# A change to a kernel

A Trainium2 kernel in raw Bass. Each change is traced through the code before it is run; then its result is given, and at the end why.

## The inputs

From the reference program:

~~~python
D_MODEL = 1024
BATCH = 1
SEQ = 256
DEPTH = 4
DEC_BATCH = 8
DEC_SEQ = 8
PAST_LEN = 2048
PAGE_SIZE = 128
N_MIXERS = 4
EPS = 1e-6
CHUNK = 128
D_A = D_MODEL
A_GROUPS = 8
A_GDIM = D_A // A_GROUPS
POOL_WINDOWS = (2, 4, 8, 16)
POOL_GROUPS = len(POOL_WINDOWS)
POOL_GDIM = D_MODEL // POOL_GROUPS
POOL_BUF = max(POOL_WINDOWS) - 1
D_C = D_MODEL
CONV_WIDTH = 31
CONV_BUF = CONV_WIDTH - 1
GDN_HEADS = 8
GDN_DK = 128
GDN_DV = 128
GDN_CONV = 4
GDN_BUF = GDN_CONV - 1
GDN_QKV = GDN_HEADS * (2 * GDN_DK + GDN_DV)
GDN_CHUNK = 64
D_FF = 2816
FFN_CONV = 3
FFN_BUF = FFN_CONV - 1
N_A = (DEPTH + 3) // 4
N_B = (DEPTH + 2) // 4
N_C = (DEPTH + 1) // 4
N_D = DEPTH // 4
kernel_name = 'hybrid_chunkmlp_pool_conformer_gdn_step'
F32 = jnp.float32
~~~

The reference program's inputs, by name, type and shape:

~~~text
x_prompt: float32 [1, 256, 1024]
x_sample: float32 [8, 8, 1024]
state_pool: float32 [1, 8, 15, 1024]
state_conv: float32 [1, 8, 30, 1024]
state_gdn_conv: float32 [1, 8, 3, 3072]
state_gdn_S: float32 [1, 8, 8, 128, 128]
state_ffn_conv: float32 [4, 8, 2, 2816]
norm_mix_g: float32 [4, 1024]
norm_ffn_g: float32 [4, 1024]
norm_final_g: float32 [1024]
a_w_in: float32 [1, 1024, 2048]
a_b_in: float32 [1, 2048]
a_ln_g: float32 [1, 1024]
a_ln_b: float32 [1, 1024]
a_w_s: float32 [1, 8, 128, 128]
a_b_s: float32 [1, 8, 128]
a_w_out: float32 [1, 1024, 1024]
b_w_grp: float32 [1, 4, 256, 256]
b_scale: float32 [1, 1024]
c_w_pw1: float32 [1, 1024, 2048]
c_b_pw1: float32 [1, 2048]
c_w_dw: float32 [1, 31, 1024]
c_b_dw: float32 [1, 1024]
c_ln_g: float32 [1, 1024]
c_ln_b: float32 [1, 1024]
c_w_pw2: float32 [1, 1024, 1024]
c_b_pw2: float32 [1, 1024]
d_w_qkv: float32 [1, 1024, 3072]
d_w_conv: float32 [1, 4, 3072]
d_w_ab: float32 [1, 1024, 16]
d_dt_bias: float32 [1, 8]
d_a_log: float32 [1, 8]
d_w_g: float32 [1, 1024, 1024]
d_o_norm_g: float32 [1, 128]
d_w_out: float32 [1, 1024, 1024]
f_w_up: float32 [4, 1024, 5632]
f_w_dw: float32 [4, 3, 2816]
f_b_dw: float32 [4, 2816]
f_w_down: float32 [4, 2816, 1024]
~~~

## The kernel

This version passes the check below. Parts that the changes do not touch are left out, as marked.

~~~python
from contextlib import ExitStack
import concourse.bass as bass
from concourse import mybir
F32 = mybir.dt.float32
F32R = mybir.dt.float32r
ACT = mybir.ActivationFunctionType
ALU = mybir.AluOpType
P = 128
D = 1024
KT = D // P
SEQ, NB, DEC = 256, 8, 8
NT = SEQ + NB * DEC
DEPTH = 4
DFF = 2816
FT = DFF // P
# ... lines 16 to 18 left out
ARENA = 10984
CONVW = 31
PETAPS = 14
POOLW = (2, 4, 8, 16)
CHUNK = 64
CHUNKS = SEQ // CHUNK
TW = 3 * P
# ... lines 26 to 29 left out
FW, PW, CW, QW = padded(2), padded(15), padded(30), padded(3)
def _columns():
    at, out = 0, {}
# ... lines 33 to 38 left out
COL, NCOL = _columns()
# ... lines 40 to 47 left out
START, _u = {}, 0
for _n, _l, _c, _w in PHASES:
    START[_n, _l] = _u
    _u += _c
UNITS = _u
def cols_of(u):
    for n, l, c, w in PHASES:
        if START[n, l] <= u < START[n, l] + c:
            return w or down_cols(u - START[n, l])
    return 0
# ... lines 58 to 63 stand in the diff
    return h + SEQ
class Steps:
    def __init__(self, eng, sem):
        self.eng, self.sem, self.n, self.off = eng, sem, 0, 0
    def mark(self, ins):
        ins.then_inc(self.sem, 1)
        self.n += 1
    def wait(self, but=0):
        self.eng.wait_ge(self.sem, self.off + (self.n - but))
    def enter(self, b, first, per):
        self.at, self.per = self.n, per
        self.off = b * per
        self.n -= first * per
    def leave(self, first, count):
        self.n += first * self.per
        assert self.n - self.at == self.per, (self.n - self.at, self.per)
        self.n += (count - 1) * self.per
        self.off = 0
def trunk_kernel(nc, t, out, layers=DEPTH):
    ctx = ExitStack()
    with ctx:
        def sb(name, shape, dt=F32):
            return ctx.enter_context(nc.sbuf_tensor(name, shape, dt))
        def sem(name):
            return ctx.enter_context(nc.semaphore(name))
        bank = [ctx.enter_context(nc.psum_tensor(f"bank{i}", [P, 512], F32)) for i in range(8)]
        acc = bank[:4]
        stat = bank[4]
        mixb = bank[5:8]
        raw = [sb(f"raw{i}", [P, UNIT]) for i in range(SLOTS)]
        whi = [sb(f"whi{i}", [P, UNIT], F32R) for i in range(SLOTS)]
# ... lines 95 to 100 stand in the diff
        Hh_spare = nc.alloc_sbuf_tensor_at("Hh_spare", [P, spare], F32, offset=nc.sbuf_base - 4 * spare)
        Hl = sb("Hl", [P, FT * NT], F32R)
        Hl_spare = nc.alloc_sbuf_tensor_at("Hl_spare", [P, spare], F32, offset=nc.sbuf_base - 4 * spare)
        par = sb("par", [P, NCOL])
        R = sb("R", [P, NT])
        sd = sb("sd", [P, NT])
        ssq = sb("ssq", [P, NT])
        sq = [sb(f"sq{i}", [P, TW]) for i in range(2)]
        hbuf = [sb(f"hbuf{i}", [P, NT]) for i in range(2)]
        tmp = [sb(f"tmp{i}", [P, NT]) for i in range(2)]
        tmb = [sb(f"tmb{i}", [P, NT]) for i in range(2)]
# ... lines 112 to 116 left out
        ones = sb("ones", [P, P])
        ident = sb("ident", [P, P])
        eps = sb("eps", [P, 1])
        M = sb("M", [P, ARENA])
        raw_full = [sem(f"raw_full{i}") for i in range(SLOTS)]
        hi_ready, lo_ready, unit_done = sem("hi_ready"), sem("lo_ready"), sem("unit_done")
        half_ready = sem("half_ready")
        evac = sem("psum_evacuated")
        g_hi, g_ready = sem("g_hi"), sem("g_ready")
        sq_ready, ssq_ready = sem("sq_ready"), sem("ssq_ready")
        stat_done, std_ready = sem("stat_done"), sem("std_ready")
        h_mid, h_hi, h_ready = sem("h_mid"), sem("h_hi"), sem("h_ready")
# ... lines 129 to 131 left out
        consts = sem("consts")
        dve_steps = sem("dve_steps")
        ln_sum, ln_stat, ln_std = sem("ln_sum"), sem("ln_stat"), sem("ln_std")
        gelu_done = sem("gelu_done")
        v_ready, vT_done, vtok_ready, mixed = sem("v_ready"), sem("vT_done"), sem("vtok_ready"), sem("mixed")
# ... lines 137 to 142 stand in the diff
        conv_taps, tanh_ready, silu_ready = sem("conv_taps"), sem("tanh_ready"), sem("silu_ready")
        l2sq_ready, l2sums = sem("l2sq_ready"), sem("l2sums")
        qk_ready, qk_hist, qk_tail = sem("qk_ready"), sem("qk_history"), sem("qk_tail")
# ... lines 146 to 156 left out
        y_ready, y_stored, fout, stored = sem("y_ready"), sem("y_stored"), sem("fout"), sem("stored")
        def col(name, i=0):
            at = COL[name] + i if isinstance(i, int) else i + COL[name]
            return par[:, at:at + 1] if isinstance(at, int) else par[:, bass.ds(at, 1)]
        def tile_of(buf, m, width=NT):
            return buf[:, m * width:(m + 1) * width] if isinstance(m, int) else buf[:, bass.ds(m * width, width)]
        def prompt(ap):
            return ap[:, 0:SEQ]
        def sample(ap, b=NB):
            return ap[:, SEQ:NT].rearrange("p (b t) -> p b t", b=b)
        def in_pad(ap, h, first, n):
            at = padded_at(h)
            return ap[:, at:at + NB * (h + DEC)].rearrange("p (b t) -> p b t", b=NB)[:, :, first:first + n]
        def tails(ap, h):
            return ap[:, SEQ - DEC:SEQ - DEC + (NB + 1) * (h + DEC)].rearrange("p (b t) -> p b t", b=NB + 1)[:, :, DEC:DEC + h]
        V3, U3 = M[:, 0:KT * NT], M[:, KT * NT:2 * KT * NT]
        at = 2 * KT * NT
        wsT = M[:, at:at + 1024]
# ... lines 175 to 184 stand in the diff
        diag = [M[:, 7296 + i * PETAPS * P:7296 + (i + 1) * PETAPS * P] for i in range(2)]
        room = [[M, 0, ARENA], [Hh_spare, 0, spare], [Hl_spare, 0, spare]]
# ... lines 187 to 205 left out
        VN = two(CHUNKS * P)
# ... lines 207 to 218 left out
        ftq = [stat[:, 0:QW], mixb[1][:, 0:QW]]
# ... lines 220 to 222 left out
        zeroed = [a[:, NT:TW] for a in (kh + vf)] + VN + VNs + [G1, RW, sq[0][:, NT:TW], sq[1][:, NT:TW]] \
            + [f[:, 0:3] for f in fpad]
# ... lines 225 to 231 stand in the diff
            return ap.rearrange("p (n t) -> p n t", n=3)
        def bcast(ap, n, w):
            return ap.rearrange("p (n t) -> p n t", n=1).to_broadcast([P, n, w])
        def sampled(ap, n=DEC):
            return ap.rearrange("p (b t) -> p b t", b=NB)
# ... lines 237 to 240 left out
        NORMS = 2 * layers
# ... lines 242 to 244 left out
        def _(sp):
            sp.dma_start(par[:, :], t["par"]).then_inc(par_in, 16)
            sp.dma_start(X[:, :], t["x"]).then_inc(x_in, 16)
# ... lines 248 to 302 left out
            for name, l, n, w in phases:
# ... lines 304 to 340 left out
                if name == "f_up" and l == 2:
# ... lines 342 to 345 left out
                    for m in range(KT):
                        z = tile_of(zpad, m, CW)
                        sp.dma_start(out["conv_p"][m], z[:, SEQ:SEQ + 30]).then_inc(stored, 16)
                        sp.dma_start(out["conv_s"][m], in_pad(z, 30, DEC, 30)).then_inc(stored, 16)
# ... lines 350 to 355 left out
                if name == "f_up":
                    if l == 0:
                        sp.wait_ge(unit_done, START["f_up", 0] + 1)
                        sp.dma_start(out["chunk_v"], V3.rearrange("p (m t) -> p m t", t=NT)[:, :, 128:NT])\
                            .then_inc(stored, 16)
                        if layers > 1:
# ... lines 362 to 368 stand in the diff
                            for m in range(KT):
                                sp.dma_start(in_pad(tile_of(zpad, m, CW), 30, 0, 30), t["c_st"][m])\
                                    .then_inc(conv_in, 16)
                if name == "f_down":
                    sp.wait_ge(tail_ready, (l + 1) * FT)
                    sp.dma_start(out["ffn"][l], fnew[:, 0:FT * 18]).then_inc(fout, 16)
            for m in range(KT):
                sp.wait_ge(y_ready, m + 1)
                sp.dma_start(out["y"][:, m * NT:(m + 1) * NT], tile_of(X, m)).then_inc(y_stored, 16)
            sp.wait_ge(y_stored, 16 * KT)
            sp.wait_ge(fout, 16 * layers)
            sp.wait_ge(stored, 16 * (1, 2, 18, GDN_STORED)[layers - 1])
        @block.gpsimd
        def _(pool):
            pool.memset(ones[:, :], 1.0).then_inc(consts, 1)
            pool.memset(eps[:, :], EPS).then_inc(consts, 1)
            pool.memset(ident[:, :], 0.0).then_inc(consts, 1)
            pool.wait_ge(consts, 3)
            pool.affine_select(out=ident[:, :], in_=ident[:, :], compare_op=ALU.not_equal, fill=1.0,
                               base=0, pattern=[[-1, P]], channel_multiplier=1).then_inc(consts, 1)
            for i in range(2):
                pool.memset(fpad[i][:, :], 0.0).then_inc(consts, 1)
            def split_lo(u, k, w):
                pool.wait_ge(hi_ready, u + 1)
                if not isinstance(u, int) or u >= SLOTS:
                    pool.wait_ge(unit_done, u - (SLOTS - 1))
                half = w // P // 2 * P
                pool.tensor_tensor(wlo[k][:, 0:half], raw[k][:, 0:half], whi[k][:, 0:half].bitcast(F32),
                                   ALU.subtract).then_inc(half_ready, 1)
                pool.tensor_tensor(wlo[k][:, half:w], raw[k][:, half:w], whi[k][:, half:w].bitcast(F32),
                                   ALU.subtract).then_inc(lo_ready, 1)
# ... lines 400 to 411 left out
            def gdn_pair(b):
# ... lines 413 to 427 left out
                for x in range(2):
                    h = b * 2 + x
                    pool.wait_ge(sv_done, h + 1)
                    last = sampled(eg[x][:, SEQ:NT])[:, :, DEC - 1:DEC].to_broadcast([P, NB, P])
                    pool.tensor_tensor(sampled(SS[x]), sampled(SS[x]), last, ALU.mult).then_inc(sdec_ready, 1)
                for x in range(2):
                    h = b * 2 + x
                    pool.wait_ge(vns_ready, h + 1)
# ... lines 436 to 441 stand in the diff
                    for k in range(4):
                        split_lo(k, k, w)
                    first = 1
                    pool.wait_ge(mix_in, 48)
                    for ap, width in ((wsT, 128), (wbd, 64)):
                        v = ap.rearrange("p (g i) -> p g i", i=width)
                        pool.affine_select(out=v, in_=v, compare_op=ALU.is_ge, fill=0.0, base=0,
                                           pattern=[[0, KT], [1, width]], channel_multiplier=-1)\
                            .then_inc(consts, 1)
                if name == "d_out":
                    first = 1
                if name == "d_vg":
# ... lines 454 to 458 left out
                    continue
                if name == "c_pw1":
                    pool.wait_ge(par_in, 16)
                    conv_body(0)
# ... lines 463 to 468 stand in the diff
                if name == "d_ab":
                    pool.wait_ge(stored, 16 * 18)
# ... lines 471 to 482 stand in the diff
            def unit(u, k, hh, hl, dst, tiles, start=True, stop=True, ready=None):
                pe.wait_ge(hi_ready, u + 1)
                pe.wait_ge(half_ready, u + 1)
                for n, kt in enumerate(tiles):
                    if n == len(tiles) // 2:
                        pe.wait_ge(lo_ready, u + 1)
                    if ready:
                        pe.wait_ge(ready[0], ready[1] + kt + 1)
                    h, lo = tile_of(hh, kt), tile_of(hl, kt)
                    wh, wl = whi[k][:, n * P:(n + 1) * P], wlo[k][:, n * P:(n + 1) * P]
                    nc.tensor.matmul(dst, wh, h, start=start and n == 0, stop=False)
                    nc.tensor.matmul(dst, wh, lo, start=False, stop=False)
                    ins = nc.tensor.matmul(dst, wl, h, start=False, stop=stop and n == len(tiles) - 1)
                ins.then_inc(unit_done, 1)
            def in_unit(u, k, ready=None):
                if not isinstance(u, int) or u > 2:
                    pe.wait_ge(evac, u - 2)
                unit(u, k, Gh, Gl, acc[k][:, 0:NT], range(KT), ready=ready)
            def norm_stat(e):
                pe.wait_ge(ssq_ready, KT * (e + 1))
                if e == 0:
                    pe.wait_ge(consts, 1)
                nc.tensor.matmul(stat[:, 0:NT], ones[:, :], ssq[:, :], start=True, stop=True).then_inc(stat_done, 1)
            def ln_stat_sum(n):
                pe.wait_ge(ln_sum, n)
# ... lines 508 to 514 stand in the diff
            def more_bodies(name, l, first, end):
                u0 = START[name, l]
                with pe.Fori(first, end) as b:
                    for k in range(4):
                        in_unit(b * 4 + (u0 + k), k)
            def out_phase(name, l, tiles_of):
                u0, h0 = START[name, l], htile(l, False)
                for m in range(KT):
                    pe.wait_ge(evac, u0 + m - 2)
                    unit(u0 + m, m % 4, Hh, Hl, acc[m % 4][:, 0:NT], tiles_of(m), ready=(h_ready, h0))
            def down_phase(l):
                u0, h0 = START["f_down", l], htile(l, True)
                def out_tile(u, i, free, ready=None):
                    pe.wait_ge(evac, free)
                    for q, (a, z) in enumerate(PARTS):
# ... lines 530 to 539 stand in the diff
                down_phase(l)
            first_body("a_in", 0, 0)
            for k in range(4):
                in_unit(4 + k, k)
            in_unit(8, 0)
            in_unit(9, 1)
# ... lines 546 to 551 left out
            pe.wait_ge(consts, 8)
            def v_transposes(g):
# ... lines 554 to 556 left out
                v, dst = tile_of(V3, g), mixb[g % 2]
                nc.tensor.transpose(dst[:, 0:128], v[:, 0:128], ident[:, :])
                nc.tensor.transpose(dst[:, 128:256], v[:, 128:256], ident[:, :])
                nc.tensor.transpose(dst[0:64, 256:384], v[:, 256:320], ident[:, :]).then_inc(vT_done, 1)
            def position_mix(g):
# ... lines 562 to 564 left out
                vt, w, dst = vtok[g % 2], wsT[:, g * 128:(g + 1) * 128], mixb[2]
# ... lines 566 to 571 left out
                if g + 1 < KT:
                    v_transposes(g + 1)
                position_mix(g)
# ... lines 575 to 582 stand in the diff
                def conv_taps_of(m, i):
                    pe.wait_ge(z_ready, m + 1)
                    pe.wait_ge(diag_ready, m + 1)
                    if not isinstance(m, int) or m >= 2:
                        pe.wait_ge(conv_read, m - 1)
                    z, at = tile_of(zpad, m, CW), padded_at(30)
                    zs = z[:, at:at + NB * 38].rearrange("p (b t) -> p b t", b=NB)
                    for part in range(2):
                        for n in range(PETAPS):
                            k = DVETAPS + n
                            src = zs[:, :, k:k + DEC] if part else z[:, k:k + SEQ]
                            dst = sample(mixb[i]) if part else prompt(mixb[i])
# ... lines 595 to 601 stand in the diff
                in_unit(u0 + 3, 3)
                conv_taps_of(0, 0)
                with pe.Fori(1, 4) as b:
# ... lines 605 to 611 left out
                out_phase("c_pw2", 2, lambda m: range(KT))
                ffn(2)
            if layers > 3:
# ... lines 615 to 621 stand in the diff
                    pe.wait_ge(l2sq_ready, n + 1)
                    for c in range(3):
                        at = n + 16 * c
                        dst = mixb[0][:, at:at + 1] if isinstance(at, int) else mixb[0][:, bass.ds(at, 1)]
                        ins = nc.tensor.matmul(dst, sq[i][:, c * P:(c + 1) * P], ones[:, 0:1], start=True, stop=True)
                    ins.then_inc(l2sums, 1)
                def turn(dst, src, n=3, w=P):
                    for c in range(n):
                        ins = nc.tensor.transpose(dst[0:w, c * P:(c + 1) * P], src[:, c * w:(c + 1) * w], ident[:, :])
                    return ins
                u0 = START["d_qk", 3]
                for k in range(4):
                    in_unit(u0 + k, k)
                    if k == 0:
                        pe.wait_ge(ab_v, G_READY)
                        turn(mixb[1], G1).then_inc(ab_t, 1)
# ... lines 638 to 778 left out
        def _(act):
            def split_hi(u, full, k, w):
# ... lines 781 to 783 left out
                nc.scalar.activation(whi[k][:, 0:w], raw[k][:, 0:w], ACT.Copy).then_inc(hi_ready, 1)
            def ahead(u0, b, k, w, body=4):
                s = (k + 2) % 4
                if isinstance(b, int):
                    u = u0 + body * b + k + 2
                    if u < LAST:
                        split_hi(u, 16 * (u // 4 + 1), s, cols_of(u))
                else:
                    split_hi(b * body + (u0 + k + 2), b * (4 * body) + 16 * ((u0 + k + 2) // 4 + 1), s,
                             w or down_cols(k + 2))
# ... lines 794 to 796 left out
            def hidden_hi(t_, kt, i):
                act.wait_ge(h_mid, t_ + 1)
                separate(kt)
                nc.scalar.activation(tile_of(Hh, kt), hbuf[i][:, :], ACT.Copy).then_inc(h_hi, 1)
            def residual(e, m, i, x_ready, value):
                act.wait_ge(x_ready, value)
# ... lines 803 to 809 stand in the diff
            def std(done, value, ready):
                act.wait_ge(done, value)
                nc.scalar.activation(sd[:, :], stat[:, 0:NT], ACT.Sqrt, scale=1.0 / D,
                                     bias=eps[:, 0:1]).then_inc(ready, 1)
            def history(j, i):
                nc.scalar.activation(in_pad(fpad[i], 2, 0, 2), tile_of(fst, j, 16).rearrange("p (b t) -> p b t", b=NB),
                                     ACT.Copy).then_inc(hist_ready, 1)
            def gate_hi(t_, kt, i):
                act.wait_ge(h_mid, t_ + 1)
                separate(kt)
                nc.scalar.activation(tile_of(Hh, kt), mixb[i][:, 0:NT], ACT.Copy).then_inc(h_hi, 1)
            def up_body(l, b, first=False, last=False):
                u0, h0 = START["f_up", l], htile(l, True)
                for i in range(2):
# ... lines 824 to 832 left out
                    nc.scalar.activation(mixb[i][:, 0:FW - 2], mixb[i][:, 0:FW - 2], ACT.Silu,
                                         bias=col("f", j * 4 + (l * FT * 4 + 3))).then_inc(sil_ready, 1)
                    new = tile_of(fnew, j, 18).rearrange("p (b t) -> p b t", b=NB + 1)
                    nc.scalar.activation(new, tails(fpad[i], 2), ACT.Copy).then_inc(tail_ready, 1)
                    if not last:
                        history(j + 2, i)
            def down_body(l, b):
                u0 = START["f_down", l]
                for i in range(2):
# ... lines 842 to 847 stand in the diff
                history(1, 1)
                up_body(l, 0, True)
                with act.Fori(1, 10) as b:
                    up_body(l, b)
# ... lines 852 to 857 stand in the diff
            def out_phase(name, l, split=0):
                u0 = START[name, l]
                for m in range(KT):
                    if m >= split:
                        ahead(u0, 0, m, 0)
                    residual(2 * l + 1, m, m % 2, evac, u0 + m + 1)
            act.wait_ge(par_in, 16)
            act.wait_ge(consts, 2)
# ... lines 866 to 869 left out
            for n in range(16):
# ... lines 871 to 873 left out
                act.wait_ge(evac, n + 1)
                nc.scalar.activation(tile_of(V3 if n < 8 else U3, n % 8), tmp[n % 2][:, :],
                                     ACT.Gelu_apprx_tanh, bias=col("a_b", (8 + n) % 16)).then_inc(gelu_done, 1)
            std(ln_stat, 2, ln_std)
            for g in range(KT):
# ... lines 879 to 882 left out
                nc.scalar.activation(vtok[g % 2][0:64, 256:384], mixb[g % 2][0:64, 256:384], ACT.Copy)\
                    .then_inc(vtok_ready, 1)
                if g >= 1:
                    hidden_hi(g - 1, g - 1, (g - 1) % 2)
            hidden_hi(7, 7, 1)
# ... lines 888 to 897 stand in the diff
                def glu_body(b, first=False):
                    for i in range(2):
                        m = b * 2 + i
                        ahead(u0, b, 2 * i, UNIT)
                        if first and i == 0:
                            std(stat_done, 5, std_ready)
                        ahead(u0, b, 2 * i + 1, UNIT)
                        act.wait_ge(evac, b * 4 + (u0 + 2 * i + 2))
                        separate(m)
                        nc.scalar.activation(tmb[i][:, :], tmb[i][:, :], ACT.Sigmoid,
                                             bias=col("c_b1", m * 2 + 1)).then_inc(sig_ready, 1)
# ... lines 909 to 913 left out
                for m in range(KT):
                    h0 = htile(2, False)
# ... lines 916 to 922 left out
            if layers > 3:
# ... lines 924 to 992 left out
                def gdn_pair(b):
# ... lines 994 to 1017 left out
                    for x in range(2):
                        act.wait_ge(osum_done, b * 2 + (x + 1))
                        nc.scalar.activation(sq[x][:, 0:NT], bank[4 * x + 2][:, 0:NT], ACT.Sqrt, scale=1.0 / P,
                                             bias=eps[:, 0:1]).then_inc(osd_ready, 1)
# ... lines 1022 to 1027 left out
                act.wait_ge(stored, 16 * GDN_STORED)
# ... lines 1029 to 1031 left out
        def _(dve):
            S = Steps(dve, dve_steps)
            vec = nc.vector
            def hidden_lo(t_, kt, i):
                dve.wait_ge(h_hi, t_ + 1)
# ... lines 1037 to 1043 stand in the diff
                                             op1=ALU.subtract).then_inc(g_ready, 1)
                dve.wait_ge(sq_ready, m + (e * KT + 1))
                if first:
                    vec.tensor_copy(ssq[:, :], sq[i][:, 0:NT]).then_inc(ssq_ready, 1)
                else:
                    dve.wait_ge(ssq_ready, m + e * KT)
                    vec.tensor_tensor(ssq[:, :], ssq[:, :], sq[i][:, 0:NT], ALU.add).then_inc(ssq_ready, 1)
            def factor(ready, value):
                dve.wait_ge(ready, value)
                S.mark(vec.reciprocal(R[:, :], sd[:, :]))
                S.wait()
            def gate_lo(t_, kt, i):
                dve.wait_ge(h_hi, t_ + 1)
                vec.tensor_tensor(tile_of(Hl, kt), mixb[i][:, 0:NT], tile_of(Hh, kt).bitcast(F32),
                                  ALU.subtract).then_inc(h_ready, 1)
# ... lines 1059 to 1083 left out
                u0, h0 = START["f_up", l], htile(l, True)
# ... lines 1085 to 1097 left out
            def down_body(l, b, first=False):
                u0 = START["f_down", l]
                for i in range(2):
                    m = b * 2 + i
                    dve.wait_ge(unit_done, b * 8 + (u0 + 4 * i + 4))
                    vec.tensor_tensor(tile_of(X, m), acc[i][:, 0:NT], tile_of(X, m), ALU.add).then_inc(evac, 4)
                    residual(2 * l + 2, m, i, first and i == 0)
# ... lines 1105 to 1117 left out
            def out_phase(name, l, add):
                u0 = START[name, l]
                for m in range(KT):
                    dve.wait_ge(unit_done, u0 + m + 1)
                    add(m, acc[m % 4][:, 0:NT], tile_of(X, m)).then_inc(evac, 1)
                    residual(2 * l + 1, m, m % 2, m == 0)
# ... lines 1124 to 1167 left out
            for g in range(KT):
# ... lines 1169 to 1175 left out
                if g >= 1:
                    S.wait()
# ... lines 1178 to 1180 left out
                vec.tensor_tensor(sample(tmp[g % 2]), sample(mixb[2]),
                                  bs[:, 0:DEC].rearrange("p (n t) -> p n t", n=1).to_broadcast([P, NB, DEC]),
                                  ALU.add).then_inc(mix_read, 1)
                dve.wait_ge(mix_read, g + 1)
                if g >= 2:
                    dve.wait_ge(h_ready, g - 1)
                vec.tensor_tensor(hbuf[g % 2][:, :], tmp[g % 2][:, :], tile_of(U3, g), ALU.mult).then_inc(h_mid, 1)
                hidden_lo(g, g, g % 2)
# ... lines 1189 to 1238 stand in the diff
                        u = b * 4 + (u0 + 2 * i)
                        dve.wait_ge(unit_done, u + 1)
                        if not first:
                            dve.wait_ge(z_ready, m - 1)
                        vec.tensor_tensor(tmp[i][:, :], acc[2 * i][:, 0:NT], R[:, :], ALU.mult).then_inc(evac, 1)
                        dve.wait_ge(unit_done, u + 2)
                        vec.tensor_tensor(tmb[i][:, :], acc[2 * i + 1][:, 0:NT], R[:, :], ALU.mult).then_inc(evac, 1)
# ... lines 1246 to 1250 left out
                        vec.scalar_tensor_tensor(out=zs[:, :, 30:38], in0=sample(tmp[i]), scalar=col("c_b1", m * 2),
                                                 in1=sample(tmb[i]), op0=ALU.add, op1=ALU.mult).then_inc(z_ready, 1)
                        dve.wait_ge(z_ready, m + 1)
                        S.wait()
# ... lines 1255 to 1520 left out
                vec.scalar_tensor_tensor(out=x, in0=x, scalar=col("gain", 8 * KT + m), in1=R[:, :],
                                         op0=ALU.mult, op1=ALU.mult).then_inc(y_ready, 1)
# ... lines 1523 to 1541 left out
    inv = np.zeros((4, 16), np.float32)
    for g, w in enumerate(POOLW):
        inv[g] = 1.0 / np.minimum(np.arange(16) + 1, w)
# ... lines 1545 to 1560 left out
    par = np.zeros((P, NCOL), np.float32)
# ... lines 1562 to 1642 left out
~~~

## The check

Each version is built for the chip and then run in the instruction-level simulator with its race detector on. The run must end, and the outputs must be finite and agree with the reference within bounds. A version can fail by a data race, a semaphore race, a deadlock, NaN or inf, wrong values, a read of memory that it has not written, or a refusal by the build. The simulator fills memory that was never written with NaN and refuses most reads of bytes that still belong to an earlier tile. The race detector takes semaphore waits and drains, with what follows from them, as order. Queue order serves between TensorE's matmuls and transposes, except in the row-tile case below; on another engine it does not order a compute instruction's write after an earlier compute instruction's read, whatever the distance. It also counts as data races, when nothing orders them, two engines on one PSUM bank and 32-partition quadrant, reads included; two matmuls from different row tiles of one tiling mode into one bank and quadrant; and two Pool instructions in which different Q7 cores both read or both write the same 16 partitions, the cores being counted from each operand's start partition. A wait on an engine's compute instruction covers its earlier compute instructions. Most reads of SBUF or PSUM bytes last written under another tensor's name are refused, padding included.

## Change 1, to the kernel above

~~~diff
--- before.py
+++ after.py
@@ -58,6 +58,8 @@
 def down_cols(k):
     a, b = PARTS[k % 4]
     return (b - a) * P
+def gains(e):
+    return KT * (e - (e > 2))
 def htile(layer, ffn):
     return layer * (KT + FT) + (KT if ffn else 0)
 def padded_at(h):
@@ -95,6 +97,7 @@
         wlo = [sb(f"wlo{i}", [P, UNIT], F32R) for i in range(SLOTS)]
         X = sb("X", [P, KT * NT])
         Gh = sb("Gh", [P, KT * NT], F32R)
+        Gf = nc.alloc_sbuf_tensor_at("Gf", [P, KT * NT], F32, offset=nc.sbuf_base - 4 * KT * NT)
         Gl = sb("Gl", [P, KT * NT], F32R)
         Hh = sb("Hh", [P, FT * NT], F32R)
         spare = (FT - KT) * NT
@@ -137,6 +140,10 @@
         mix_read = sem("mix_read")
         sig_ready, z_ready, ca_done = sem("sig_ready"), sem("z_ready"), sem("ca_done")
         conv_in, pool_in = sem("conv_in"), sem("pool_in")
+        band_steps, band_ready, band_scaled = sem("band_steps"), sem("band_ready"), sem("band_scaled")
+        x_turned, xT_ready, p_turned, pT_ready = sem("x_turned"), sem("xT_ready"), sem("p_turned"), sem("pT_ready")
+        colsum_done, colstd_ready, pooled = sem("colsum_done"), sem("colstd_ready"), sem("pooled")
+        r_ready, pool_state = sem("r_ready"), sem("pool_state")
         diag_ready, conv_done, conv_read = sem("diag_ready"), sem("conv_done"), sem("conv_read")
         gdn_in, rows_stored, rows_in = sem("gdn_in"), sem("rows_stored"), [sem("rows_in0"), sem("rows_in1")]
         states_in = [sem("states_in0"), sem("states_in1")]
@@ -175,10 +182,20 @@
         wbd = M[0:64, at + 1024:at + 1536]
         bsb = M[:, at + 1536:at + 2560]
         vtok = [M[:, at + 2560 + 384 * i:at + 2560 + 384 * (i + 1)] for i in range(2)]
-        hp = [M[:, PW * i:PW * (i + 1)] for i in range(2)]
-        lv = [M[:, PW * (2 + i):PW * (3 + i)] for i in range(2)]
-        pst = M[:, 4 * PW:4 * PW + KT * NB * 15]
-        pnew = M[:, 4 * PW + KT * NB * 15:4 * PW + KT * (2 * NB + 1) * 15]
+        pst = M[:, 0:KT * NB * 15]
+        pnew = M[:, KT * NB * 15:KT * (2 * NB + 1) * 15]
+        at = KT * (2 * NB + 1) * 15
+        xT = [M[:, at + TW * m:at + TW * (m + 1)] for m in range(KT)]
+        at += KT * TW
+        pstT = M[0:NB * 15, at:at + KT * P]
+        at += KT * P
+        BW = 2 * P + 16 + 2 * NB * DEC
+        band = [M[:, at + BW * g:at + BW * (g + 1)] for g in range(4)]
+        at += 4 * BW
+        bandr = [M[:, at + BW * g:at + BW * (g + 1)] for g in range(4)]
+        at += 4 * BW
+        rcol = M[:, at:at + 4]
+        BAND0, BAND1, BANDN, BANDO = 0, P + 16, 2 * P + 16, 2 * P + 16 + NB * DEC
         Z3 = M[:, 0:KT * NT]
         zpad = M[:, KT * NT:KT * NT + KT * CW]
         DVETAPS = CONVW - PETAPS
@@ -225,7 +242,7 @@
         scr_g = nc.dram_tensor("scr_g", [HEADS, 2, NT], F32).ap()
         scr_n = nc.dram_tensor("scr_n", [2 * HEADS, NT], F32).ap()
         GDN_STORED = 18 + 1 + 2 * HEADS
-        ZEROS = 11 + len(zeroed)
+        ZEROS = 9 + len(zeroed)
         BETA, GC, KDEC, EG = 0, 32, 64, 96
         C_BETA, C_GC, C_KDEC, C_EG, C_BEG = (HEADS * i for i in range(5))
         def tile3(ap):
@@ -362,7 +379,7 @@
                             sp.wait_ge(stored, 16)
                             sp.dma_start(pst, t["b_st"]).then_inc(pool_in, 16)
                     if l == 1:
-                        sp.wait_ge(unit_done, START["f_up", 1] + 1)
+                        sp.wait_ge(pool_state, 3)
                         sp.dma_start(out["pool"], pnew).then_inc(stored, 16)
                         if layers > 2:
                             sp.wait_ge(stored, 32)
@@ -436,6 +453,57 @@
                     pool.tensor_tensor(sampled(VX[x]), bcast(VNs[x], NB, P),
                                        mseq.rearrange("p (b t) -> p b t", t=1).to_broadcast([P, NB, P]),
                                        ALU.mult).then_inc(vx_ready, 1)
+            def pooling_bands(g):
+                w, B = POOLW[g], band[g]
+                x, y = B[:, BAND0:BAND1], B[:, BAND1:BANDN]
+                n, o = B[0:64, BANDN:BANDO], B[0:120, BANDO:BW]
+                G.mark(pool.memset(B[:, 16:BW], 1.0 / w))
+                G.mark(pool.tensor_copy(B[:, 0:16], par[:, COL["inv"] + 16 * g:COL["inv"] + 16 * g + 16]))
+                G.wait()
+                G.mark(pool.affine_select(out=x, in_=x, compare_op=ALU.is_ge, fill=0.0, base=0,
+                                          pattern=[[1, P + 16]], channel_multiplier=-1))
+                G.mark(pool.affine_select(out=y, in_=y, compare_op=ALU.is_ge, fill=0.0, base=0,
+                                          pattern=[[1, P]], channel_multiplier=-1))
+                n3, o3 = sampled(n), sampled(o)
+                G.mark(pool.affine_select(out=n3, in_=n3, compare_op=ALU.is_ge, fill=0.0, base=0,
+                                          pattern=[[DEC, NB], [1, DEC]], channel_multiplier=-1))
+                G.mark(pool.affine_select(out=o3, in_=o3, compare_op=ALU.is_ge, fill=0.0, base=w - 16,
+                                          pattern=[[-15, NB], [-1, DEC]], channel_multiplier=1))
+                G.wait()
+                G.mark(pool.affine_select(out=x, in_=x, compare_op=ALU.is_ge, fill=0.0, base=w - 1,
+                                          pattern=[[-1, P + 16]], channel_multiplier=1))
+                G.mark(pool.affine_select(out=y, in_=y, compare_op=ALU.is_ge, fill=0.0, base=w - 1,
+                                          pattern=[[-1, P]], channel_multiplier=1))
+                G.mark(pool.affine_select(out=n3, in_=n3, compare_op=ALU.is_ge, fill=0.0, base=0,
+                                          pattern=[[-DEC, NB], [0, DEC]], channel_multiplier=1))
+                pool.affine_select(out=o3, in_=o3, compare_op=ALU.is_ge, fill=0.0, base=14,
+                                   pattern=[[15, NB], [0, DEC]], channel_multiplier=-1).then_inc(band_ready, 1)
+                G.wait()
+                G.mark(pool.affine_select(out=n3, in_=n3, compare_op=ALU.is_ge, fill=0.0, base=w - 1,
+                                          pattern=[[-DEC, NB], [-1, DEC]], channel_multiplier=1))
+                pool.tensor_tensor(x[:, 0:P], x[:, 0:P], ident[:, :], ALU.subtract).then_inc(band_ready, 1)
+                pool.tensor_tensor(y, y, ident[:, :], ALU.subtract).then_inc(band_ready, 1)
+                G.wait()
+                pool.tensor_tensor(n, n, ident[0:64, 0:64], ALU.subtract).then_inc(band_ready, 1)
+            def pool_states():
+                pool.wait_ge(r_ready, 1)
+                pool.wait_ge(pool_in, 16)
+                pool.wait_ge(g_hi, KT * 3)
+                x = Gf[:, :].rearrange("p (m t) -> p m t", t=NT)
+                new = pnew.rearrange("p (m t) -> p m t", t=135)
+                old = pst.rearrange("p (m b t) -> p m b t", b=NB, t=15)
+                pool.tensor_tensor(new[:, :, 0:15], x[:, :, SEQ - 15:SEQ], R[:, SEQ - 15:SEQ]
+                                   .rearrange("p (m t) -> p m t", m=1).to_broadcast([P, KT, 15]),
+                                   ALU.mult).then_inc(pool_state, 1)
+                for b in range(NB):
+                    ins = pool.tensor_tensor(new[:, :, 22 + 15 * b:30 + 15 * b], x[:, :, SEQ + DEC * b:SEQ + DEC * (b + 1)],
+                                             R[:, SEQ + DEC * b:SEQ + DEC * (b + 1)]
+                                             .rearrange("p (m t) -> p m t", m=1).to_broadcast([P, KT, DEC]), ALU.mult)
+                ins.then_inc(pool_state, 1)
+                for b in range(NB):
+                    ins = pool.tensor_copy(new[:, :, 15 + 15 * b:22 + 15 * b], old[:, :, b, 8:15])
+                ins.then_inc(pool_state, 1)
+            G = Steps(pool, band_steps)
             for name, l, n, w in phases:
                 u0, first = START[name, l], 0
                 if name == "a_in":
@@ -463,6 +531,19 @@
                     with pool.Fori(1, 4) as b:
                         conv_body(b)
                     continue
+                if name == "f_down" and l == 0:
+                    pool.wait_ge(stored, 16)
+                    for b in range(n // 4):
+                        for k in range(4):
+                            split_lo(b * 4 + u0 + k, k, down_cols(k))
+                        if b in (1, 3, 5, 6):
+                            pooling_bands((1, 3, 5, 6).index(b))
+                    continue
+                if name == "b_grp":
+                    for k in range(4):
+                        split_lo(u0 + k, k, w)
+                    pool_states()
+                    first = 1
                 with pool.Fori(first, n // 4) as b:
                     for k in range(4):
                         split_lo(b * 4 + (u0 + k), k, w or down_cols(k))
@@ -471,12 +552,9 @@
                     pool.wait_ge(std_ready, 7)
                     for ap in zeroed:
                         pool.memset(ap, 0.0).then_inc(consts, 1)
-                if name == "f_up" and l in (0, 1) and l + 1 < layers:
-                    pool.wait_ge(stored, 16 * (l + 1))
-                    if l == 0:
-                        for i in range(2):
-                            pool.memset(hp[i][:, 0:15], 0.0).then_inc(consts, 1)
-                    else:
+                if name == "f_up" and l == 1 and l + 1 < layers:
+                    pool.wait_ge(stored, 32)
+                    if True:
                         pool.memset(zpad.rearrange("p (m c) -> p m c", c=CW)[:, :, 0:30], 0.0).then_inc(consts, 1)
         @block.tensor
         def _(pe):
@@ -508,7 +586,7 @@
                 nc.tensor.matmul(stat[:, 0:NT], ones[:, :], ssq[:, :], start=True, stop=True).then_inc(ln_stat, 1)
             def first_body(name, l, e):
                 u0 = START[name, l]
-                in_unit(u0, 0, (g_ready, KT * e))
+                in_unit(u0, 0, (g_ready, gains(e)))
                 norm_stat(e)
                 for k in range(1, 4):
                     in_unit(u0 + k, k)
@@ -530,10 +608,51 @@
                         unit(u + q, q, Hh, Hl, acc[i][:, 0:NT], range(a, z), q == 0, q == 3, ready)
                 out_tile(u0, 0, u0 - 3, (h_ready, h0))
                 out_tile(u0 + 4, 1, u0)
+                if l == 0:
+                    for m in range(2, KT):
+                        out_tile(u0 + 4 * m, m % 2, u0 + 4 * (m - 1))
+                        if m == KT - 1:
+                            turn_pool_state()
+                        turn_x(m - 2)
+                    turn_x(KT - 2)
+                    turn_x(KT - 1)
+                    return
                 with pe.Fori(1, 4) as b:
                     for i in range(2):
                         u = b * 8 + (u0 + 4 * i)
                         out_tile(u, i, u - 4)
+            def turn_x(m):
+                pe.wait_ge(g_hi, 2 * KT + m + 1)
+                if m >= 2:
+                    pe.wait_ge(xT_ready, m - 1)
+                x, dst = tile_of(Gf, m), mixb[m % 2]
+                nc.tensor.transpose(dst[:, 0:128], x[:, 0:128], ident[:, :])
+                nc.tensor.transpose(dst[:, 128:256], x[:, 128:256], ident[:, :])
+                nc.tensor.transpose(dst[0:64, 256:384], x[:, 256:320], ident[:, :]).then_inc(x_turned, 1)
+            def turn_pool_state():
+                pe.wait_ge(pool_in, 16)
+                for m in range(KT):
+                    ins = nc.tensor.transpose(acc[2 + m // 4][0:120, m % 4 * P:(m % 4 + 1) * P], tile_of(pst, m, 120), ident[:, :])
+                ins.then_inc(p_turned, 1)
+            def column_sums():
+                pe.wait_ge(ssq_ready, KT * 3)
+                nc.tensor.matmul(mixb[2][:, 0:1], ssq[:, 0:128], ones[:, 0:1], start=True, stop=True)
+                nc.tensor.matmul(mixb[2][:, 1:2], ssq[:, 128:256], ones[:, 0:1], start=True, stop=True)
+                nc.tensor.matmul(mixb[2][0:64, 2:3], ssq[:, 256:320], ones[:, 0:1], start=True, stop=True).then_inc(colsum_done, 1)
+            def pool_tile(m):
+                g, dst = m // 2, mixb[m % 2]
+                B, C, px = bandr[g], band[g], pstT[:, m * P:(m + 1) * P]
+                pe.wait_ge(xT_ready, KT)
+                pe.wait_ge(pT_ready, 2)
+                pe.wait_ge(band_scaled, 3 * (g + 1))
+                if m >= 2:
+                    pe.wait_ge(h_ready, htile(1, False) + m - 1)
+                nc.tensor.matmul(dst[:, 128:256], xT[m][:, 128:256], B[:, BAND1:BANDN], start=True, stop=False)
+                nc.tensor.matmul(dst[:, 128:144], xT[m][:, 0:128], B[:, 128:144], start=False, stop=True)
+                nc.tensor.matmul(dst[:, 0:128], xT[m][:, 0:128], B[:, 0:128], start=True, stop=True)
+                nc.tensor.matmul(dst[:, 256:320], px, C[0:120, BANDO:BW], start=True, stop=False)
+                nc.tensor.matmul(dst[:, 256:320], xT[m][0:64, 256:384], B[0:64, BANDN:BANDO], start=False, stop=True)\
+                    .then_inc(pooled, 1)
             def ffn(l):
                 first_body("f_up", l, 2 * l + 1)
                 more_bodies("f_up", l, 1, 11)
@@ -575,8 +694,17 @@
             out_phase("a_out", 0, lambda m: range(KT))
             ffn(0)
             if layers > 1:
+                column_sums()
                 norm_stat(2)
-                out_phase("b_grp", 1, lambda m: (m // 2 * 2, m // 2 * 2 + 1))
+                u0 = START["b_grp", 1]
+                pool_tile(0)
+                pool_tile(1)
+                for m in range(KT):
+                    if m + 2 < KT:
+                        pool_tile(m + 2)
+                    pe.wait_ge(evac, u0 + m - 2)
+                    unit(u0 + m, m % 4, Hh, Hl, acc[m % 4][:, 0:NT], (m // 2 * 2, m // 2 * 2 + 1),
+                         ready=(h_ready, htile(1, False)))
                 ffn(1)
             if layers > 2:
                 u0 = START["c_pw1", 2]
@@ -595,7 +723,7 @@
                             ins = nc.tensor.matmul(dst, diag[i][:, n * P:(n + 1) * P], src,
                                                    start=n == 0, stop=n == PETAPS - 1)
                     ins.then_inc(conv_done, 1)
-                in_unit(u0, 0, (g_ready, KT * 4))
+                in_unit(u0, 0, (g_ready, gains(4)))
                 norm_stat(4)
                 in_unit(u0 + 1, 1)
                 in_unit(u0 + 2, 2)
@@ -615,7 +743,7 @@
                 u0 = START["d_ab", 3]
                 pe.wait_ge(evac, u0)
                 for q in range(4):
-                    unit(u0 + q, q, Gh, Gl, acc[0][:, 0:NT], range(2 * q, 2 * q + 2), q == 0, q == 3, (g_ready, 48))
+                    unit(u0 + q, q, Gh, Gl, acc[0][:, 0:NT], range(2 * q, 2 * q + 2), q == 0, q == 3, (g_ready, gains(6)))
                 norm_stat(6)
                 pe.wait_ge(consts, ZEROS)
                 def l2_sum(n, i):
@@ -803,7 +931,10 @@
                 if not isinstance(m, int) or e * KT + m >= 2:
                     act.wait_ge(ssq_ready, m + (e * KT - 1))
                 separate(m)
-                if e < NORMS:
+                if e == 2:
+                    nc.scalar.activation(tile_of(Gf, m), tile_of(X, m), ACT.Copy,
+                                         scale=col("gain", m + e * KT)).then_inc(g_hi, 1)
+                elif e < NORMS:
                     nc.scalar.activation(tile_of(Gh, m), tile_of(X, m), ACT.Copy,
                                          scale=col("gain", m + e * KT)).then_inc(g_hi, 1)
                 nc.scalar.activation(sq[i][:, 0:NT], tile_of(X, m), ACT.Square).then_inc(sq_ready, 1)
@@ -842,6 +973,17 @@
                     for q in range(4):
                         ahead(u0, b, 4 * i + q, 0, 8)
                     residual(2 * l + 2, b * 2 + i, i, evac, b * 8 + (u0 + 4 * i + 4))
+                    if l == 0 and 2 * b + i >= 2:
+                        if 2 * b + i == KT - 1:
+                            act.wait_ge(p_turned, 1)
+                            for c in range(2):
+                                nc.scalar.activation(pstT[:, 512 * c:512 * (c + 1)], acc[2 + c][0:120, :],
+                                                     ACT.Copy).then_inc(pT_ready, 1)
+                        x_columns(2 * b + i - 2)
+            def x_columns(m):
+                act.wait_ge(x_turned, m + 1)
+                nc.scalar.activation(xT[m][:, 0:256], mixb[m % 2][:, 0:256], ACT.Copy)
+                nc.scalar.activation(xT[m][0:64, 256:384], mixb[m % 2][0:64, 256:384], ACT.Copy).then_inc(xT_ready, 1)
             def ffn(l):
                 act.wait_ge(fst_in, 16 * (l + 1))
                 history(0, 0)
@@ -852,6 +994,12 @@
                 up_body(l, 10, last=True)
                 gate_hi(htile(l, True) + FT - 1, FT - 1, 1)
                 down_body(l, 0)
+                if l == 0:
+                    for b in range(1, 4):
+                        down_body(l, b)
+                    x_columns(KT - 2)
+                    x_columns(KT - 1)
+                    return
                 with act.Fori(1, 3) as b:
                     down_body(l, b)
                 down_body(l, 3)
@@ -888,10 +1036,23 @@
             out_phase("a_out", 0)
             ffn(0)
             if layers > 1:
+                act.wait_ge(colsum_done, 1)
+                nc.scalar.activation(rcol[:, 0:2], mixb[2][:, 0:2], ACT.Sqrt, scale=1.0 / D, bias=eps[:, 0:1])
+                nc.scalar.activation(rcol[0:64, 2:3], mixb[2][0:64, 2:3], ACT.Sqrt, scale=1.0 / D, bias=eps[0:64, 0:1])\
+                    .then_inc(colstd_ready, 1)
                 std(stat_done, 3, std_ready)
+                u0 = START["b_grp", 1]
+                def pooled_hi(m):
+                    act.wait_ge(pooled, m + 1)
+                    nc.scalar.activation(tile_of(Hh, m), mixb[m % 2][:, 0:NT], ACT.Copy).then_inc(h_hi, 1)
+                pooled_hi(0)
+                pooled_hi(1)
+                act.wait_ge(pool_state, 2)
                 for m in range(KT):
-                    hidden_hi(htile(1, False) + m, m, m % 2)
-                out_phase("b_grp", 1)
+                    if m + 2 < KT:
+                        pooled_hi(m + 2)
+                    ahead(u0, 0, m, 0)
+                    residual(3, m, m % 2, evac, u0 + m + 1)
                 ffn(1)
             if layers > 2:
                 u0 = START["c_pw1", 2]
@@ -1037,7 +1198,7 @@
                 vec.tensor_tensor(tile_of(Hl, kt), hbuf[i][:, :], tile_of(Hh, kt).bitcast(F32),
                                   ALU.subtract).then_inc(h_ready, 1)
             def residual(e, m, i, first):
-                if e < NORMS:
+                if e < NORMS and e != 2:
                     dve.wait_ge(g_hi, m + (e * KT + 1))
                     vec.scalar_tensor_tensor(out=tile_of(Gl, m), in0=tile_of(X, m), scalar=col("gain", m + e * KT),
                                              in1=tile_of(Gh, m).bitcast(F32), op0=ALU.mult,
@@ -1189,50 +1350,40 @@
             out_phase("a_out", 0, plain_add)
             ffn(0)
             if layers > 1:
-                factor(std_ready, 3)
-                dve.wait_ge(pool_in, 16)
-                dve.wait_ge(consts, 10)
-                h0, at = htile(1, False), padded_at(15)
+                dve.wait_ge(colstd_ready, 1)
+                S.mark(vec.reciprocal(rcol[:, 0:2], rcol[:, 0:2]))
+                S.mark(vec.reciprocal(rcol[0:64, 2:3], rcol[0:64, 2:3]))
+                dve.wait_ge(band_ready, 16)
+                S.wait()
+                for g in range(4):
+                    B, C = band[g], bandr[g]
+                    vec.tensor_scalar(C[:, BAND0:BAND1], B[:, BAND0:BAND1], rcol[:, 0:1], None, ALU.mult).then_inc(band_scaled, 1)
+                    vec.tensor_scalar(C[:, BAND1:BANDN], B[:, BAND1:BANDN], rcol[:, 1:2], None, ALU.mult).then_inc(band_scaled, 1)
+                    vec.tensor_scalar(C[0:64, BANDN:BANDO], B[0:64, BANDN:BANDO], rcol[0:64, 2:3], None, ALU.mult)\
+                        .then_inc(band_scaled, 1)
+                dve.wait_ge(std_ready, 3)
+                vec.reciprocal(R[:, :], sd[:, :]).then_inc(r_ready, 1)
+                h0, u0 = htile(1, False), START["b_grp", 1]
+                def pooled_lo(m):
+                    dve.wait_ge(h_hi, h0 + m + 1)
+                    vec.tensor_tensor(tile_of(Hl, m), mixb[m % 2][:, 0:NT], tile_of(Hh, m).bitcast(F32),
+                                      ALU.subtract).then_inc(h_ready, 1)
+                pooled_lo(0)
+                pooled_lo(1)
                 for m in range(KT):
-                    i, w = m % 2, POOLW[m // 2]
-                    h_, x, g = hp[i], tile_of(X, m), col("gain", 2 * KT + m)
-                    S.wait()
-                    S.mark(vec.tensor_copy(in_pad(h_, 15, 0, 15), tile_of(pst, m, 120).rearrange("p (b t) -> p b t", b=NB)))
-                    S.mark(vec.scalar_tensor_tensor(out=h_[:, 15:at], in0=prompt(x), scalar=g, in1=prompt(R),
-                                                    op0=ALU.mult, op1=ALU.mult))
-                    S.mark(vec.scalar_tensor_tensor(out=in_pad(h_, 15, 15, DEC), in0=sample(x), scalar=g, in1=sample(R),
-                                                    op0=ALU.mult, op1=ALU.mult))
-                    S.wait()
-                    new = tile_of(pnew, m, 135)
-                    S.mark(vec.tensor_copy(new[:, 0:15], h_[:, SEQ:SEQ + 15]))
-                    S.mark(vec.tensor_copy(new[:, 15:135].rearrange("p (b t) -> p b t", b=NB), in_pad(h_, 15, DEC, 15)))
-                    src, size, n = h_, 2, 0
-                    while size <= w:
-                        dst = lv[n % 2]
-                        S.mark(vec.tensor_tensor(dst[:, size - 1:PW], src[:, size - 1:PW],
-                                                 src[:, size - 1 - size // 2:PW - size // 2], ALU.add))
-                        S.wait()
-                        src, size, n = dst, size * 2, n + 1
-                    hb = hbuf[i]
-                    dve.wait_ge(h_ready, h0 + m - 1)
-                    S.mark(vec.tensor_tensor(tmb[0][:, 0:16], src[:, 15:31], par[:, COL["inv"] + 16 * (m // 2):COL["inv"] + 16 * (m // 2) + 16], ALU.mult))
-                    S.mark(vec.scalar_tensor_tensor(out=hb[:, 16:SEQ], in0=src[:, 31:at], scalar=1.0 / w, in1=h_[:, 31:at],
-                                                    op0=ALU.mult, op1=ALU.subtract))
-                    S.mark(vec.scalar_tensor_tensor(out=sample(hb), in0=in_pad(src, 15, 15, DEC), scalar=1.0 / w,
-                                                    in1=in_pad(h_, 15, 15, DEC), op0=ALU.mult, op1=ALU.subtract))
-                    S.wait()
-                    vec.tensor_tensor(hb[:, 0:16], tmb[0][:, 0:16], h_[:, 15:31], ALU.subtract).then_inc(h_mid, 1)
-                    if m >= 1:
-                        hidden_lo(h0 + m - 1, m - 1, 1 - i)
-                hidden_lo(h0 + 7, 7, 1)
-                out_phase("b_grp", 1, lambda m, ps, x: vec.scalar_tensor_tensor(
-                    out=x, in0=ps, scalar=col("b_scale", m), in1=x, op0=ALU.mult, op1=ALU.add))
+                    if m + 2 < KT:
+                        pooled_lo(m + 2)
+                    x = tile_of(X, m)
+                    dve.wait_ge(unit_done, u0 + m + 1)
+                    vec.scalar_tensor_tensor(out=x, in0=acc[m % 4][:, 0:NT], scalar=col("b_scale", m), in1=x,
+                                             op0=ALU.mult, op1=ALU.add).then_inc(evac, 1)
+                    residual(3, m, m % 2, m == 0)
                 ffn(1)
             if layers > 2:
                 factor(std_ready, 5)
                 u0, at = START["c_pw1", 2], padded_at(30)
                 dve.wait_ge(conv_in, 16 * KT)
-                dve.wait_ge(consts, 11)
+                dve.wait_ge(consts, 9)
                 def glu_body(b, first=False):
                     for i in range(2):
                         m = b * 2 + i
~~~

### Trace

1. The diff, hunk by hunk:
 - `gains(e)` gives the `g_ready` base with e=2 dropped.
 - `Gf` is an F32 tensor at the bytes of `Gh`.
 - New semaphores: band, turn, colsum, `pooled`, `r_ready`, `pool_state`.
 - `M` is laid out anew: `pst`, `pnew`, `xT`, `pstT`, `band`, `bandr`, `rcol`. `hp` and `lv` are gone.
 - `ZEROS` falls from 11 to 9 plus the list.
 - SP: the `pool` output waits on `pool_state` 3.
 - Pool: `pooling_bands` and `pool_states`, `f_down` 0 unrolled, a `b_grp` branch, two memsets removed.
 - PE: `turn_x`, `turn_pool_state`, `column_sums`, `pool_tile`; banks 2, 3 and 5 to 7.
 - Act: `Gf` written at e=2, `x_columns`, `pstT` copies, `rcol`, `pooled_hi`, a `pool_state` wait.
 - DVE: no `Gl` at e=2, band scaling, `pooled_lo`, consts wait 11 becomes 9.

2. `gains`. `g_ready` is incremented by `residual` only when `e != 2`, so e=3 starts at 16, e=4 at 24 and e=6 at 40. `gains(3)`=16, `gains(4)`=24, `gains(6)`=40. `g_hi` still counts at e=2, so `g_hi >= m + (e*KT+1)` stays right. Counts agree.

3. `Gf`. `KT*NT*4` = 10240 bytes, placed directly behind the base after `Gh`, so it covers `Gh`. Each tile m is written under the name `Gf` before PE's wait `g_hi, 2*KT+m+1` is met, and all eight before Pool's wait `g_hi, 24` is met. The next `Gh` write, at e=3, follows Act's `wait_ge(pool_state, 2)` and its `x_turned` 8. No foreign read.

4. `M`. `pnew` ends at 2040, `xT` at 5112, `pstT` at 6136, `band` at 7736, `bandr` at 9336, `rcol` at 9340, below 10984. `xT[0]` at 2040:2424 overlaps `V3`, which the `chunk_v` DMA reads. Is Act ordered after that DMA? SP waits `stored, 16` before it sends `pst`, and the `f_down` weights come later in its program, so Act's `raw_full` waits carry the order (the SP load lines are left out). Pool waits `stored, 16` itself. `wbd`, `bsb` and `vtok` have their last readers before the `a_out` units, and Pool's `unit_done` waits cover those.

5. Bands. For x, t−s >= 0 and w−1+s−t >= 0 remain. For `o3`, p−15b >= t+16−w and p <= 15b+14. Each in-place round is parted by `G.wait()`, and all operands start at partition 0. `band_ready` has 4 increments per g, 16 in all, which is DVE's value. `ident` and `par` reach Pool through PE's `consts` 8, Act's `par_in` and later `unit_done` waits. These close.

6. `f_down` 0. START is 16 (`a_in`) + 8 + 44 = 68, with 32 units, so `b_grp` starts at 100. Trip m=2: PE does `out_tile`, then `turn_x(0)` on `g_hi` 17, which Act gave at m=0. Act then runs `residual` for tile 2 and `x_columns(0)`. Middle trip m=5: `turn_x(3)` needs `xT_ready` 2, from `x_columns(1)` in Act's trip 3. Trip m=7: `turn_pool_state` writes banks 2 and 3, whose `f_up` results were evacuated by `evac >= u0` at the second tile. `turn_x(7)` needs `xT_ready` 6, from `x_columns(5)`, which Act reaches after `p_turned`. No cycle here.

7. `pool_tile`. The start=True at columns 0:128 clears bits of the whole bank after the 128:256 group is finished. By the Trainium skill's PSUM page only bits are cleared, not data, so the sums stay. The last pair opens and closes in adjacent matmuls. All operands start at row 0. `pT_ready` 2 and `xT_ready` 8 order Act's bank reads before later writes. `consts`: 4 + 2 + 2 = 8, then the `zpad` memset makes 9, which matches DVE and `ZEROS`.

8. Transition into `b_grp`, Act's side. Which unit is the last that Act has split before its new wait? `ahead` splits `u = u0 + body*b + k + 2`. The last call in `down_body(0, 3)` has k=7: 68 + 24 + 7 + 2 = 101. Thus units 0 to 101 are split and `hi_ready` = 102. Then Act runs the `rcol` roots, `std(stat_done, 3, std_ready)`, `pooled_hi(0)`, `pooled_hi(1)` and
 `act.wait_ge(pool_state, 2)`.
 None of these calls `split_hi`. Unit 102 is split by `ahead(u0, 0, m, 0)` at m=0, after that wait on the same engine.

9. Pool's side. The branch reads
 `for k in range(4): split_lo(u0 + k, k, w)`, then `pool_states()`.
 `split_lo` begins with `pool.wait_ge(hi_ready, u + 1)`. k=0 needs 101 and k=1 needs 102, both met. k=2 needs `hi_ready >= 103`. `pool_state` gets its first increment only inside `pool_states()`, after all four calls.

10. Can anything else break this? `hi_ready` is incremented in `split_hi` on Act, one per unit. If the left-out start of Act had split more than two units, `ahead` would split units twice, since it goes on at k+2 and covers each later unit up to those of `b_grp` once; so the lead is two. The left-out lines cannot lift `hi_ready` in this stretch, because the Act block of `b_grp` is fully printed. Pool waits for 103, Act waits for `pool_state` 2, and each increment stands behind the other's wait.

11. The others: PE does `pool_tile(0)` and `(1)`, then `pool_tile(2)` after `h_ready`, then stops in unit 100 at `ready=(h_ready, ...)` or soon after. Its first units pass, since `h_ready` for tiles 0 and 1 comes from `pooled_lo`. Unit 102 can never start, and DVE stops at `pooled_lo(2)`, as `pooled_hi(2)` is also behind the Act wait. Nothing releases the cycle.

12. Remaining: `R` is rewritten for e=3 only after `std_ready` 4, which follows Act's `pool_state` wait, so Pool's reads would be ordered. The SP `conv_in` writes into `zpad` come after the `f_up` 1 loads, which appear to trail PE's pool matmuls (the slot waits are left out).

13. Weighing: no race, unwritten read or illegal operand was found before `b_grp`. The cycle between Act's `wait_ge(pool_state, 2)` and Pool's `wait_ge(hi_ready, 103)` is independent of timing and holds on every schedule. The forecast is a hang at the start of `b_grp`.

Verdict before the run: it deadlocks (chance of passing: 3 in 100).

### Result

The version deadlocked.

~~~text
DeadlockException: Deadlock detected!
simulate(): machine quiescent with 32 timeline(s) still parked — deadlock:
  core 0 I-11427: parked on SemWait { wait: SyncWait { sync_type: semaphore, id: 116, ant_name: Some("h_hi"), wait_mode: sem_ge_imm, wait_value: Some(33), wait_reg: None }, receive_overhead_ns: 7 }
  core 0 I-1525: parked on SemWait { wait: SyncWait { sync_type: semaphore, id: 104, ant_name: Some("hi_ready"), wait_mode: sem_ge_imm, wait_value: Some(103), wait_reg: None }, receive_overhead_ns: 8 }
  core 0 I-297: parked on SemWait { wait: SyncWait { sync_type: semaphore, id: 107, ant_name: Some("half_ready"), wait_mode: sem_ge_reg, wait_value: None, wait_reg: Some("SP_tmp_294") }, receive_overhead_ns: 0 }
  core 0 I-4030: parked on SemWait { wait: SyncWait { sync_type: semaphore, id: 117, ant_name: Some("h_ready"), wait_mode: sem_ge_imm, wait_value: Some(33), wait_reg: None }, receive_overhead_ns: 29 }
[cut]
~~~

## Trying a fix

Steps 8 to 10 found it: I-1525 parks on `hi_ready` 103, behind Act's `pool_state` 2. `pool_states()` must precede Pool's splits. Also, the removed DVE code gave eight `h_mid` counts that `gate_hi` needs: 60 wanted, likely 52 reached. `pool_tile` must supply them.

~~~diff
--- before.py
+++ after.py
@@ -541,7 +541,7 @@
                     continue
                 if name == "b_grp":
+                    pool_states()
                     for k in range(4):
                         split_lo(u0 + k, k, w)
-                    pool_states()
                     first = 1
                 with pool.Fori(first, n // 4) as b:
@@ -653,5 +653,5 @@
                 nc.tensor.matmul(dst[:, 256:320], px, C[0:120, BANDO:BW], start=True, stop=False)
                 nc.tensor.matmul(dst[:, 256:320], xT[m][0:64, 256:384], B[0:64, BANDN:BANDO], start=False, stop=True)\
-                    .then_inc(pooled, 1)
+                    .then_inc(h_mid, 1)
             def ffn(l):
                 first_body("f_up", l, 2 * l + 1)
@@ -1044,5 +1044,5 @@
                 u0 = START["b_grp", 1]
                 def pooled_hi(m):
-                    act.wait_ge(pooled, m + 1)
+                    act.wait_ge(h_mid, htile(1, False) + m + 1)
                     nc.scalar.activation(tile_of(Hh, m), mixb[m % 2][:, 0:NT], ACT.Copy).then_inc(h_hi, 1)
                 pooled_hi(0)
~~~

`pool_states()` needs only `r_ready`, `pool_in` and `g_hi` 24, none of which needs Pool's split of unit 100 or later, so Act gets `pool_state` 2 and splits 102. `h_mid` passes from 30 to 38 by the eight pooled tiles; PE's counts follow DVE's earlier ones through `h_ready`, and DVE's later ones follow through `unit_done`. The risk lies in left-out waits, the overlaid arena and values that the hang hid. Chance of passing: 77 in 100.

The patched version passed the check.

The run confirms both changes together, though neither alone; the patched version was not run on a chip. They cure the fault. The splits of units 100 and 101 now stand behind `pool_states()`, which gives up their chance to run before it; calling it at `k == 2` would keep that. So "must precede Pool's splits" is too strict: only the splits from unit 102 on have to follow `pool_states()`. The "likely 52" rests on left-out lines, and the `h_mid` hang was never shown. It is the total of all the increments, not a count at the hang: the first `gate_hi` of `ffn(1)` already asks for 39, and DVE's `gate_lo` waits for Act's `h_hi`, so the stop would come earlier. Nor must `pool_tile` be the source: lowering the later `h_mid` waits by eight would also balance the count.

## Why change 1 failed

The rule comes from the code: each wait precedes, on its own engine, the increment that the other needs. Before the change Act needed Pool's splits of `b_grp` through the `evac` wait in `residual`, which for tile m needs unit 100 + m. `ahead` had split unit 102 + m before that wait, so no cycle formed.

For `h_mid`, `gate_hi` waits for the absolute `t_ + 1`, which DVE's removed increments had kept true.

A chip would hang too, since the same semaphore waits can never be met.

The trace in hindsight. The forecast was right, and steps 8 and 9 decided it. The message prints Pool's wait for 103; the 102 is counted from the code, and Act's own wait on `pool_state` is not among the printed lines.

Step 11 is loose in "then stops in unit 100 at `ready=(h_ready, ...)` or soon after": units 100 and 101 need `hi_ready` 101 and 102 and `h_ready` up to 32, all met, so PE goes on to `pool_tile(4)`, which waits for `h_ready` 33 as printed.

Step 10 inferred the lead of two units without the left-out start of Act; the printed 103 fits it. Steps 4 and 12 rested partly on left-out SP lines.

The trace did not count `h_mid`, eight increments short after `b_grp`; the patched version restores them.

To carry over. When a change adds a wait on one engine ahead of the work that feeds a second engine's prefetch, compare the last unit already fed with the last unit the second engine needs before it signals back. When a block is removed, recount the semaphores that later waits take as absolute totals.
